# A change to a kernel

A Trainium2 kernel in raw Bass. Each change is traced through the code before it is run; then its result is given, and at the end why.

## The inputs

From the reference program:

~~~python
D_MODEL = 1024
BATCH = 1
SEQ = 256
DEPTH = 2
HEAD_DIM = 64
N_HEADS = 4
MIX_WIDTH = N_HEADS * HEAD_DIM
N_BRANCH = 4
NORM_EPS = 1e-6
MASK_VALUE = -1e30
SB_QBLOCK = 128
RWKV_DECAY_LORA = 64
RWKV_AAA_LORA = 64
RWKV_MV_LORA = 32
RWKV_GATE_LORA = 128
RWKV_GN_EPS = 64e-5
MOBA_BLOCK = 256
MOBA_TOPK = 3
MOBA_QCHUNK = 32
ROPE_THETA = 500000.0
ROPE_DIM = HEAD_DIM // 4
HGRN_CHUNK = 16
D_FF = -(-(8 * D_MODEL) // (3 * 256)) * 256
SB_COLS = 3 * MIX_WIDTH
RWKV_COLS = 3 * MIX_WIDTH + RWKV_DECAY_LORA + RWKV_AAA_LORA + RWKV_GATE_LORA
MOBA_COLS = 3 * MIX_WIDTH
HGRN_COLS = 4 * MIX_WIDTH
SB_OFF = 0
RWKV_OFF = SB_OFF + SB_COLS
MOBA_OFF = RWKV_OFF + RWKV_COLS
HGRN_OFF = MOBA_OFF + MOBA_COLS
GATE_OFF = HGRN_OFF + HGRN_COLS
IN_COLS = GATE_OFF + N_BRANCH * D_MODEL
DEPTH_2 = 1
GRID_W = 64
CTX_LEN = 256
MLA_HEADS = 8
QK_NOPE = 128
QK_ROPE = 64
V_DIM = 128
Q_LORA = 384
KV_LORA = 256
ROPE_BASE = 10000.0
ROPE_PAIRS = QK_ROPE // 4
Q_BLOCK = 128
ML_HEADS = 4
def setup_inputs(seed=0):
    out = dict(first_inputs(seed))
    for name, value in second_inputs(seed + 1).items():
        if name != "x":
            out[name + "_2"] = value
    return out
def setup_inputs(seed=0):
    import zlib
    import numpy as np
    out = dict(_drawn_inputs(seed))
    spreads = {}
    factors = {'rwkv_k_k': 5.491,
     'rwkv_gn_w': 5.96,
     'rwkv_gn_b': 6.034,
     'rwkv_v0': 5.82,
     'hgrn_gn_g': 6.109,
     'final_g': 2.674,
     'ctx_2': 3.308,
     'b_mod_2': 3.99,
     'norm1_2': 8.0,
     'q_norm_2': 8.0,
     'w_uq_2': 3.894,
     'kv_norm_2': 8.0,
     'conv_b_2': 8.0,
     'ml_norm_2': 8.0,
     'ml_skip_2': 8.0,
     'norm2_2': 8.0,
     'final_norm_2': 2.803}
    for name, (base, spread) in spreads.items():
        noise = np.random.default_rng([zlib.crc32(name.encode()), seed]).standard_normal(out[name].shape)
        drawn = base * np.exp(spread * noise) if base else spread * noise
        out[name] = jnp.asarray(drawn.astype(out[name].dtype))
    for name, factor in factors.items():
        out[name] = (out[name] * factor).astype(out[name].dtype)
    return out
~~~

## The kernel

This version passes the check below. Parts that the changes do not touch are left out, as marked.

~~~python
from contextlib import ExitStack
import numpy as np
import concourse.bass as bass
from concourse import mybir
ALU = mybir.AluOpType
ACT = mybir.ActivationFunctionType
F32 = mybir.dt.float32
I32 = mybir.dt.int32
U32 = mybir.dt.uint32
AX = mybir.AxisListType.X
L = 2
DFF = 2816
# ... lines 13 to 17 left out
IN1 = 7680
IN2 = 4800
SLOT = 4096
NSLOT = 3
MORE = 6
LOWER = 2
EARLY, LATE = 1856, 144
def constants():
# ... lines 26 to 28 left out
    parts = {}
# ... lines 30 to 53 left out
    ch = np.arange(128) % 64
# ... lines 55 to 121 left out
class Line:
# ... lines 123 to 129 left out
    def mark(self, *names):
        for name in names:
            assert not self.final or self.table[name] == (self.sem, self.n), name
            self.table[name] = (self.sem, self.n)
    def wait_ge(self, *names):
        for name in names:
            if name is None or (not self.final and name not in self.table):
                continue
            self.wait_at(*self.table[name])
# ... lines 139 to 145 left out
    def tt(self, out, x, y, op):
        self.own()
        return self.e.tensor_tensor(out, x, y, op)
# ... lines 149 to 153 left out
    def stt(self, out, x, s, y, op0, op1):
        self.own()
        return self.e.scalar_tensor_tensor(out=out, in0=x, scalar=s, in1=y, op0=op0, op1=op1)
# ... lines 157 to 168 left out
    def act(self, out, x, f, scale=1.0, bias=None, accum=None):
# ... lines 170 to 175 left out
        return self.e.activation(out, x, f, scale=scale, **kw)
    def group(self, out, pairs, first=True, end=True):
        n = len(pairs)
        for i, (l, r) in enumerate(pairs):
            ins = self.e.matmul(out, l, r, start=first and i == 0, stop=end and i == n - 1)
        return ins
    def group3(self, out, parts, first=True, end=True):
        return self.group(out, [(fr(l), fr(r)) for wh, wl, xh, xl in parts
                                for l, r in ((wh, xh), (wh, xl), (wl, xh))], first, end)
class Counted:
    def then_inc(self, sem, n):
        return self
class Counter:
    def wait_ge(self, sem, value):
        return Counted()
# ... lines 191 to 197 left out
def fr(ap):
    return ap.bitcast(mybir.dt.float32r)
def mix(mixers, fill, plan, rest=True):
# ... lines 201 to 210 left out
class Space:
    pass
def build(nc, a, outs, coff, ooff, ocols):
    with ExitStack() as ctx:
        sem = lambda n: ctx.enter_context(nc.semaphore(n))
        s_pe, s_v, s_a = sem("s_pe_results"), sem("s_v_results"), sem("s_a_results")
        s_g = sem("s_g_results")
        s_first, s_cst0, s_par, s_cst2, s_ctx, s_out = (sem("s_first_loads"), sem("s_cst0"), sem("s_parameters"),
                                                        sem("s_cst2"), sem("s_ctx"), sem("s_out"))
# ... lines 220 to 226 stand in the diff
        low = ctx.enter_context(nc.sbuf_tensor("low", [128, LOW], F32))
        with nc.sbuf_tensor("high", [128, RLEN], F32) as high:
            pass
        rarena = ctx.enter_context(nc.sbuf_tensor("rarena", [128, RLEN], mybir.dt.float32r))
        banks = [ctx.enter_context(nc.psum_tensor(f"ps{i}", [128, 512], F32)) for i in range(8)]
        slots = [ring[:, i, :] for i in range(NSLOT)]
        slots += [high[:, RLEN - (i + 1) * SLOT:RLEN - i * SLOT] for i in range(MORE)]
        slots += [low[:, LOW - (i + 1) * SLOT:LOW - i * SLOT] for i in range(LOWER)]
        place = {"top": 0, "rtop": 0}
# ... lines 236 to 243 left out
        def alloc(*shape):
            n = int(np.prod(shape))
            o = place["top"]
            if o < LOW < o + n:
                o = LOW
            place["top"] = o + n
            assert place["top"] <= ARENA, (place["top"], ARENA)
            return shaped(low[:, o:o + n] if o < LOW else high[:, o - LOW:o - LOW + n], shape)
# ... lines 252 to 261 left out
        def ralloc_low(*shape):
            o = place["top"] - LOW
            place["top"] += int(np.prod(shape))
            return shaped(rarena[:, o:o + int(np.prod(shape))].bitcast(F32), shape)
# ... lines 266 to 271 left out
        def pc(key, i=0, n=1):
            return col[:, ooff[key] + i:ooff[key] + i + n]
        misc = lambda i: c("misc")[:, i:i + 1]
        flat = lambda z: z.rearrange("p a b -> p (a b)")
        halves = lambda z, n=2: z.rearrange("p (a n) -> p a n", a=n)
        x = alloc(8, 256)
        mod = alloc(48, 2)
        cc = alloc(8, 2)
        late = alloc(LATE)
# ... lines 281 to 301 left out
        top_p = place["top"]
        B = Space()
        B.mg = alloc(8, 256)
        B.xg = B.mg
        B.gates = alloc(8, 256)
        ys = [alloc(2, 256) for _ in range(3)]
# ... lines 308 to 313 stand in the diff
        B.mqk = alloc(4, 256)
        B.mv = alloc(2, 256)
        B.hq = alloc(2, 256)
        B.hf = alloc(2, 256)
        B.hi = alloc(2, 256)
        B.hg = alloc(2, 256)
# ... lines 320 to 338 stand in the diff
        R.ec = alloc(2, 256)
        R.ene = alloc(4, 256)
# ... lines 341 to 346 stand in the diff
        R.Lm = alloc(8, 128)
        R.Lq = R.Lm.rearrange("p (j q) n -> p j q n", q=2)
        R.D = flat(R.rp)[:, 0:1024].rearrange("p (a n) -> p a n", a=8)
        R.DT = flat(R.rp)[:, 1024:2048].rearrange("p (a n) -> p a n", a=8)
# ... lines 351 to 356 stand in the diff
        free_to(mark)
        gx = [B.gates] + [alloc(8, 256) for _ in range(2)]
        H = Space()
        H.key = alloc(2, 256)
        H.lf = alloc(2, 256)
        H.qd = alloc(2, 256)
        H.ST = alloc(8, 128)
        H.STt = alloc(4, 128)
        H.y = alloc(2, 256)
        H.tmp = alloc(2, 256)
        H.st = alloc(2, 8)
        K = Space()
        K.az = alloc(4, 384)
        K.lk = alloc(4, 384)
        M = Space()
# ... lines 372 to 377 left out
        F.tmp, F.up, F.rs = alloc(2, 512), alloc(512), alloc(256)
        F.sq = B.gates
        F.buf = [ralloc(2, 2048) for _ in range(3)]
        F.hh, F.hl = ralloc(8, 256), ralloc(8, 256)
# ... lines 382 to 400 left out
        T.R, T.rs1, T.qrs, T.krs = T.sgz[:, 3, :], T.sgz[:, 4, :], T.sgz[:, 0, :], flat(T.sgz[:, 1:3, :])
# ... lines 402 to 407 left out
        T.buf = [ralloc_low(2, 2048) for _ in range(3)]
# ... lines 409 to 424 left out
        T.g3 = alloc(512)
# ... lines 426 to 454 left out
        E.sq = flat(E.xs).rearrange("p (a n) -> p a n", a=4)
# ... lines 456 to 458 left out
        E.rs = alloc(2, 3)
# ... lines 460 to 471 left out
        E.SG = halves(low[:, top_2 - 256:top_2 + 768])
# ... lines 473 to 475 left out
        E.y = flat(E.hid)
        E.g2b, E.fb = flat(E.SG), flat(E.Sm)
        E.ot = halves(flat(x))
# ... lines 479 to 487 stand in the diff
        RP = [6, 7, 4, 5, 2, 3, 0, 1]
        EARLY_STEPS = ((4, 6), (4, 5, 6, 7))
        hc = [(hd, t) for t in range(2) for hd in range(4)]
# ... lines 491 to 505 left out
        TJOBS = []
        for nm, c0, w, N in IN2:
            for s0 in range(0, w, 512):
                parts = [(o, min(256, w - o)) for o in range(s0, min(w, s0 + 512), 256)]
# ... lines 510 to 526 left out
        def sync_program(S):
            turn = {"n": 0}
            held, landed = {}, {}
            def load(name, *pieces, at=None):
# ... lines 531 to 534 left out
                S.wait_ge(held.get(i))
                for view, src in pieces:
                    S.e.dma_start(view(slots[i]), src).then_inc(s_slot[i], 16)
                    landed[i] = landed.get(i, 0) + 16
                table[name] = (s_slot[i], landed[i])
                slot_of[name] = i
# ... lines 541 to 556 stand in the diff
            def branch(l, n):
                load(f"{l}b{n}", (lambda t: t[:, 0:2048], a["w_branch"][l, n]))
            def none(n):
                for _ in range(n):
# ... lines 561 to 563 left out
            for l in range(L):
                for c0, w in RP_LOADS:
                    columns(f"{l}w{c0}", a["w_in"][l], 8, c0, w)
                    if l == 0 and c0 == RP_LOADS[0][0]:
                        S.e.dma_start(cst0[:, :], a["cst0"]).then_inc(s_cst0, 16)
                if l == 0:
# ... lines 570 to 576 stand in the diff
                for n in (0, 2, 3):
                    branch(l, n)
                for half in range(2):
                    columns(f"{l}o{half}", a["w_out"][l], 8, 512 * half, 512)
                for m, j in enumerate(FJOBS):
# ... lines 582 to 618 left out
        def tensor_program(PE):
# ... lines 620 to 623 left out
            def take_bank(i, made, release):
                PE.wait_ge(freed.get(i))
# ... lines 626 to 637 left out
            def one(out, l, r):
                return PE.e.matmul(out, l, r, start=True, stop=True)
            def sums(name, sq, n, N, kind="m"):
# ... lines 641 to 671 stand in the diff
                    b = take_bank(5, f"mod{g3}.ps", f"mod{g3}.row")
                    for kq in range(4):
                        w = wslot(f"mod{g3}{kq}").rearrange("p (k j n) -> p k j n", k=2, j=4)
                        PE.wait_ge(f"mod{g3}{kq}")
                        for k in range(2):
                            for j in range(4):
                                ins = PE.e.matmul(b[32 * j:32 * j + 2, :], cc[:, 2 * kq + k, :], w[:, k, j, :],
                                                  start=kq == 0 and k == 0, stop=kq == 3 and k == 1)
                        ins.then_inc(*PE(f"mod{g3}{kq}.used"))
# ... lines 681 to 683 left out
                    PE.wait_ge(f"mod{g3}.row")
                    b = take_bank(5, f"mod{g3}.t", f"mod{g3}.out")
                    transposes([(b[:, 128 * i:128 * i + 128], mrow[:, 128 * i:128 * i + 128])
                                for i in range(4)]).then_inc(*PE(f"mod{g3}.t"))
                    yield
            def rwkv(l):
                PE.wait_ge(f"{l}th", f"{l}th1")
# ... lines 691 to 693 left out
                ins.then_inc(*PE(f"{l}lw.ps"))
# ... lines 695 to 697 left out
                ins.then_inc(*PE(f"{l}av.ps"))
                yield
                PE.wait_ge(f"{l}sg")
# ... lines 701 to 705 left out
                if l:
                    PE.wait_ge(f"{l}p5")
                    b = take("m", f"{l}vv.ps", f"{l}vv")
                    PE.group(b[0:32, 0:256], [(v1r[:, i, :], R.v[:, i, :]) for i in range(2)]).then_inc(
                        *PE(f"{l}vv.ps"))
                    yield
                    PE.wait_ge(f"{l}vv")
# ... lines 713 to 715 left out
                    ins.then_inc(*PE(f"{l}vg.ps"))
# ... lines 717 to 726 left out
                PE.wait_ge(f"{l}lw")
# ... lines 728 to 782 left out
                for t in range(2):
                    if t:
                        PE.wait_ge(f"{l}S")
                    for q in range(2):
                        b = take("m", f"{l}W{t}{q}.ps", f"{l}W{t}{q}")
                        for i in range(2):
                            hd, po, n = 2 * i + q, 64 * q, 4 * t + 2 * i + q
                            prs = [(R.M4[:, n, 256:384], R.Vt[:, t, 64 * hd:64 * hd + 64])]
# ... lines 791 to 802 left out
                    for q in range(2):
                        b = take("m", f"{l}y{t}{q}.ps", f"{l}y{t}{q}")
                        for i in range(2):
                            hd, po, n = 2 * i + q, 64 * q, 4 * t + 2 * i + q
                            prs = [(R.M4[:, n, 128:256], R.U[:, 64 * hd:64 * hd + 64]),
# ... lines 808 to 932 left out
            def hgrn_out(l):
                PE.wait_ge(f"{l}hl71")
                b = take("m", f"{l}hy.ps", f"{l}hy")
                for t in range(2):
                    for hd in range(4):
                        prs = [(H.ST[:, at_(hd, t), :], B.hi[:, t, 64 * hd:64 * hd + 64])]
# ... lines 939 to 966 left out
            def ffn(l):
# ... lines 968 to 970 left out
                for m, j in enumerate(FJOBS):
                    if m == 1:
                        sums(f"{l}n2", F.sq, 1, 256)
                    if l == 1 and m == 24:
                        PE.wait_ge("cn.sq")
                        b = take_bank(4, "cn.ss", "cn.ln")
                        PE.group(b[:, 0:256], [(ones, T.ymla[:, i, :]) for i in range(8)]).then_inc(*PE("cn.ss"))
                    kn = fwidth(j) // (256 if j[0] == "f" else 512)
                    bf = F.buf[m % 3]
                    wh, wl = (halves(bf[:, q, 0:fwidth(j)], kn) for q in range(2))
# ... lines 981 to 1010 left out
            for l in range(L):
                pool["m"], pool["p"] = [0, 1, 2, 3, 4], [5, 6, 7]
                rw = rwkv(l)
                for n, i in enumerate(RP):
                    c0, w = next(z for z in RP_LOADS if z[0] <= 768 + 128 * i)
                    ld = f"{l}w{c0}"
# ... lines 1017 to 1021 left out
                    PE.wait_ge(ld)
# ... lines 1023 to 1027 left out
                    ins.then_inc(*PE(f"{l}rp{i}.ps"))
                    if n in (1, 3, 7):
                        PE.mark(f"{ld}.used")
                    if n in EARLY_STEPS[l]:
# ... lines 1032 to 1039 stand in the diff
                branch(l, 1)
                mix([hgrn(l), stick(l), moba(l)], fill, MX_PLAN)
                branch(l, 0, hgrn_out, 1)
                branch(l, 2, hgrn_turned)
                branch(l, 3)
                for half in range(2):
                    w = halves(wslot(f"{l}o{half}")[:, 0:4096], 8)
# ... lines 1047 to 1057 left out
            def columns_of(m, part):
                nm, ld, z, o, n, N, end = TJOBS[m]
                wh, wl = (halves(tbuf(m)[:, q, 0:8 * n], 8) for q in range(2))
# ... lines 1061 to 1127 left out
            def gates2():
                PE.wait_ge("hx7")
                for nm, c0, o in GATES2:
                    w = halves(wslot(f"t{nm}{o}")[:, 0:4096], 8)
                    PE.wait_ge(f"t{nm}{o}")
                    for m in range(4):
                        i = o // 128 + m
                        b = take("p", f"{nm}{i}.ps", f"{nm}{i}")
                        prs = [(w[:, k, 128 * m:128 * m + 128], T.hx[:, k, :]) for k in range(8)]
# ... lines 1137 to 1218 left out
            fill = [gates2()]
# ... lines 1220 to 1406 left out
        def scalar_program(A):
            Exp, Ln, Copy, Tanh = ACT.Exp, ACT.Ln, ACT.Copy, ACT.Tanh
            def take_copy(out, z):
                return A.act(out, z, Copy)
            def squares(name, sq, src, D):
                A.act(sq, src, ACT.Square, scale=float(D) ** -0.5).then_inc(*A(f"{name}.sq"))
            def inverse_root(name, rs, eps=misc(1)):
                A.wait_ge(f"{name}.ss")
                A.act(rs, ps(f"{name}.ss")[:, 0:rs.shape[1]], Ln, bias=eps).then_inc(*A(f"{name}.ln"))
                A.act(rs, rs, Exp, scale=-0.5).then_inc(*A(f"{name}.rs"))
            def evict(l, nm, i, out, f=Copy, scale=1.0, bias=None, name=None):
                A.wait_ge(f"{l}{nm}{i}.ps")
                A.act(out, ps(f"{l}{nm}{i}.ps")[:, 0:256], f, scale=scale, bias=bias).then_inc(
                    *A(name or f"{l}{nm}{i}.out"))
            def input_unit(l, nm, i):
                if nm == "hq":
                    if i < 2:
                        evict(l, nm, i, B.hq[:, i, :])
                    else:
                        evict(l, nm, i, B.hf[:, i - 2, :], Exp, scale=-1.0)
                if nm == "hg":
                    if i < 2:
                        evict(l, nm, i, B.hi[:, i, :])
                    else:
                        evict(l, nm, i, B.hg[:, i - 2, :], Tanh, scale=0.5, name=f"{l}{nm}{i}.th")
                if nm == "sq":
                    evict(l, nm, i, B.sqk[:, i, :], scale=0.125 if i < 2 else 1.0)
                if nm == "sv":
                    evict(l, nm, i, B.sv[:, i, :])
                if nm == "mq":
# ... lines 1437 to 1455 stand in the diff
            def modulation():
                for g3 in range(3):
                    yield from none(3)
                    A.wait_ge(f"mod{g3}.ps", "mrow")
                    for j in range(4):
                        take_copy(mrow[32 * j:32 * j + 2, :], ps(f"mod{g3}.ps")[32 * j:32 * j + 2, :]).then_inc(*A())
                    A.mark(f"mod{g3}.row")
                    yield
                    yield
            def rwkv(l):
                A.wait_ge(f"{l}p6")
                A.act(R.th[0:64, :], R.p[0:64, 6, :], Tanh).then_inc(*A(f"{l}th"))
                A.wait_ge(f"{l}lw.ps")
                A.act(R.lw, v2(ps(f"{l}lw.ps")), Tanh, scale=0.5).then_inc(*A(f"{l}lw.out"))
                A.wait_ge(f"{l}av.ps", "ha0")
# ... lines 1471 to 1475 left out
                A.act(R.sg, R.p[:, 7, :], Tanh, scale=0.5).then_inc(*A(f"{l}sg.out"))
# ... lines 1477 to 1480 left out
                if l:
                    yield
                    A.wait_ge(f"{l}vg.ps")
# ... lines 1484 to 1493 left out
                if l == 0:
                    A.act(lb[:, 1, :], dl, ACT.Sigmoid).then_inc(*A("lb"))
                    for z, k_ in enumerate(("c_2", "c_ctx_2")):
                        A.act(cc[:, :, z], pc(k_, 0, 8), Exp, scale=-1.0).then_inc(*A(f"cc{z}"))
# ... lines 1498 to 1551 left out
            def high_part(name, out, z):
                take_copy(fr(out), z).then_inc(*A(name))
            def split(l, m):
                j = FJOBS[m]
                A.wait_ge(fname(l, j), f"{l}s{m - 3}.used" if m > 2 else None)
                high_part(f"{l}sh{m}", F.buf[m % 3][:, 0, 0:fwidth(j)],
                          wslot(fname(l, j))[:, foff(j):foff(j) + fwidth(j)])
            def split2(m):
                nm, ld, z, o, n, N, end = TJOBS[m]
                A.wait_ge(ld, tused(m - 3))
                high_part(f"tsh{m}", tbuf(m)[:, 0, 0:8 * n], wslot(ld)[:, 2048 * z:2048 * z + 8 * n])
            def context(m):
# ... lines 1564 to 1568 left out
                if 26 <= m < 30:
                    for i in (2 * m - 52, 2 * m - 51):
                        A.wait_ge(f"cn.t{i}")
                        A.act(fr(T.hc[:, 0, 0, i, :]), T.ymla[:, i, :], ACT.Identity, bias=mod[:, i, 1:2]).then_inc(
# ... lines 1573 to 1598 left out
            def begin(l, i, name):
                A.wait_ge(name)
                A.act(B.xg[:, i, :], x[:, i, :], Copy, scale=pc(("norm1_g", l), i)).then_inc(*A(f"{l}xg{i}"))
                A.act(B.gates[:, i, :], x[:, i, :], ACT.Square, scale=1.0 / 32).then_inc(*A(f"{l}n1.sq{i}"))
            A.wait_at(s_first, 32)
            for l in range(L):
                if l == 0:
                    for i in range(4, 8):
                        A.act(B.xg[:, i, :], x[:, i, :], Copy, scale=pc(("norm1_g", 0), i)).then_inc(*A(f"0xg{i}"))
                    squares("0n1", B.gates, x, 1024)
                inverse_root(f"{l}n1", B.rs)
                if l == 0:
# ... lines 1611 to 1619 stand in the diff
                A.wait_ge(f"{l}mg")
                if l == 1:
                    A.e.dma_start(flat(T.ctxT), a["ctx"]).then_inc(s_ctx, 16)
# ... lines 1623 to 1626 left out
                for i in range(8):
                    A.wait_ge(f"{l}xo{i}")
                    A.act(fr(F.hh[:, i, :]), x[:, i, :], Copy, scale=pc(("norm2_g", l), i)).then_inc(*A(f"{l}n2.hi{i}"))
                    A.act(F.sq[:, i, :], x[:, i, :], ACT.Square, scale=1.0 / 32).then_inc(*A(f"{l}n2.sq{i}"))
# ... lines 1631 to 1635 left out
            for i in range(8):
                A.wait_ge(f"1x{i}")
                A.act(T.m1sq[:, i, :], x[:, i, :], ACT.Square, scale=1.0 / 32).then_inc(*A(f"fin.sq{i}"))
            inverse_root("z1", T.R, misc(3))
            for i in range(8):
                A.wait_ge(f"ln.t{i}")
                A.act(fr(T.hc[:, 1, 0, i, :]), T.ymla[:, i, :], ACT.Identity, bias=mod[:, i, 0:1]).then_inc(*A())
                A.act(T.hx[:, i, :], T.ymla[:, i, :], ACT.Identity, bias=mod[:, i, 0:1]).then_inc(*A(f"hx{i}"))
            inverse_root("fin", T.rs1)
            def xm_out(lo):
                for i in (lo, lo + 1):
                    A.wait_ge(f"xm{i}.ps", "gate_rows.used")
# ... lines 1648 to 1730 left out
            fill = [gates2()]
# ... lines 1732 to 1797 left out
            for g_ in range(4):
                A.wait_ge(f"e{g_}gate7.used", "bi2")
                for ch in range(2):
                    A.act(E.hid[:, ch, :], ps(f"eg{g_}{ch}.ps"), ACT.Silu).then_inc(*A(f"eg{g_}{ch}"))
                if g_ == 0:
# ... lines 1803 to 1805 left out
                    for hh in range(2):
                        A.wait_ge(f"g2b{hh}.ps")
                        take_copy(E.g2b[:, 512 * hh:512 * hh + 512], ps(f"g2b{hh}.ps")).then_inc(*A(f"g2b{hh}"))
# ... lines 1809 to 1825 left out
        def vector_program(V):
            mul, add, sub, big = ALU.mult, ALU.add, ALU.subtract, ALU.max
            def scaled(name, dst, src, n, gcol, rs, g2=None, shift=None):
                V.wait_ge(f"{name}.rs")
                for i in range(n):
                    V.stt(dst[:, i, :], src[:, i, :], gcol[:, i:i + 1], rs, mul, mul).then_inc(*V())
                    if shift is not None:
                        V.ts(dst[:, i, :], dst[:, i, :], g2[:, i:i + 1], mul, shift[:, i:i + 1], add).then_inc(*V())
# ... lines 1834 to 1838 left out
            def late(n, done):
                for i in range(n):
                    yield
                    if i:
                        done(i - 1)
                    yield
                done(n - 1)
            def none(n):
                for _ in range(n):
                    yield
            def input_unit(l, nm, i):
                if nm == "hg" and i > 1:
                    hg = B.hg[:, i - 2, :]
# ... lines 1852 to 1859 stand in the diff
                    V.wait_ge(f"mod{g3}.t")
                    tv = ps(f"mod{g3}.t")[:, :].rearrange("p (i j z) -> p i j z", i=4, j=4)[:, :, :, 0:2]
                    for j in range(4):
                        m0 = 4 * (4 * g3 + j)
                        V.tt(mod[:, m0:m0 + 4, :], tv[:, :, j, :],
                             pc("b_mod_2", m0, 4).unsqueeze(2).to_broadcast([128, 4, 2]), add).then_inc(*V())
# ... lines 1866 to 1878 left out
            def normed(name, y, st):
                V.wait_ge(f"{name}rs")
                V.tt(by_head(y), by_head(y), over_head(st[:, 1, :]), mul).then_inc(*V(f"{name}n"))
            def rwkv(l):
                V.wait_ge(f"{l}lw.out")
                V.ts(R.lw, R.lw, -EM05 / 2, mul, -EM05 / 2, add).then_inc(*V(f"{l}lw"))
                V.wait_ge(f"{l}sg.out")
                V.ts(R.sg, R.sg, 0.5, mul, 0.5, add).then_inc(*V(f"{l}sg"))
                V.ts(R.av, R.av, 0.5, mul, 0.5, add).then_inc(*V())
# ... lines 1888 to 1891 left out
                else:
                    V.wait_ge(f"{l}vv.ps")
                    V.cp(R.vv[0:32, :], ps(f"{l}vv.ps")[0:32, 0:256]).then_inc(*V(f"{l}vv"))
                    yield
                    yield
                    V.tt(R.dv, vfirst, R.v, sub).then_inc(*V())
                    V.wait_ge(f"{l}vg")
                    V.stt(R.dv, R.vg, 1.0, R.dv, add, mul).then_inc(*V())
                    V.stt(R.v, R.dv, 0.5, R.v, mul, add).then_inc(*V(f"{l}v"))
                for i in range(2):
                    V.ts(R.kk[:, i, :], R.k[:, i, :], pc(("rwkv_k_k", l), i), mul).then_inc(*V())
                V.tt(R.t1, R.kk, R.kk, mul).then_inc(*V(f"{l}kk2"))
# ... lines 1904 to 1907 left out
                V.tt(R.kk, R.kk, R.t1, mul).then_inc(*V())
                for i in range(2):
                    V.ts(R.t1[:, i, :], R.av[:, i, :], pc(("rwkv_k_a", l), i), mul, oka[:, l, i:i + 1], add).then_inc(*V())
                V.tt(R.k, R.k, R.t1, mul).then_inc(*V())
                for i in range(2):
                    V.stt(R.t1[:, i, :], R.r[:, i, :], pc(("rwkv_r_k", l), i), R.k[:, i, :], mul, mul).then_inc(*V())
# ... lines 1914 to 2088 left out
            def low_part(out, z, high_, *names):
                V.tt(fr(out), z, high_, sub).then_inc(*V(*names))
# ... lines 2091 to 2098 left out
            def split2(m):
                nm, ld, z, o, n, N, end = TJOBS[m]
# ... lines 2101 to 2142 left out
            def ffn(l):
                rsb = F.rs.unsqueeze(1).to_broadcast([128, 2, 256])
                def read_out(m):
                    j = FJOBS[m]
                    if j[0] == "f":
                        ch, z = j[1], j[2]
                        V.wait_ge(f"{l}f{ch}.{z}.ps", f"{l}n2.rs")
# ... lines 2150 to 2163 left out
                for m, j in enumerate(FJOBS):
# ... lines 2165 to 2176 left out
                    if j[0] == "d" and j[1][1] == 2 and j[2] == 4:
                        half = j[1][0]
                        for i in range(4):
# ... lines 2180 to 2182 left out
                            if l == 1:
                                V.stt(fin_sq[:, 4 * half + i, :], xi, z_col[:, 4 * half + i:4 * half + i + 1], xi, mul,
                                      mul).then_inc(*V(f"z1.sq{4 * half + i}"))
            V.wait_at(s_first, 32)
            V.tt(dl, pc(("hgrn_lb_logits", 1), 0, 2), pc(("hgrn_lb_logits", 0), 0, 2), sub).then_inc(*V("dl"))
            def prepared():
# ... lines 2189 to 2192 left out
                V.ts(hv0, pc("rwkv_v0", 0, 2), 0.5, mul).then_inc(*V())
                for l in range(L):
                    V.ts(hgn[:, l, :], pc(("hgrn_gn_g", l), 0, 2), 0.5, mul).then_inc(*V())
                V.memset(mrow, 0.0).then_inc(*V("mrow"))
                for z, k_ in enumerate(("c_2", "c_ctx_2")):
                    V.wait_ge(f"cc{z}")
                    one_plus_inverse(cc[:, :, z])
                    V.tt(cc[:, :, z], cc[:, :, z], pc(k_, 0, 8), mul).then_inc(*V())
                V.mark("cc")
            for l in range(L):
                if l == 0:
                    V.tt(B.xg[:, 0:4, :], x[:, 0:4, :], pc(("norm1_g", 0), 0, 4).unsqueeze(2).to_broadcast([128, 4, 256]),
                         mul).then_inc(*V("0xg0", "0xg1", "0xg2", "0xg3"))
                V.wait_ge(f"{l}n1.rs")
# ... lines 2207 to 2214 stand in the diff
                    V.stt(R.p[:, i, :], R.p[:, i, :], pc(("rwkv_mu", l), i), R.rp[:, i, 1:257], mul, add).then_inc(
                        *V(f"{l}p{i}"))
                    if l == 0 and n == 1:
                        for z in range(L):
                            V.ts(ha0[:, z, :], pc(("rwkv_a0", z), 0, 2), 0.5, mul).then_inc(*V())
                            V.ts(oka[:, z, :], pc(("rwkv_k_a", z), 0, 2), -1.0, mul, 1.0, add).then_inc(*V())
# ... lines 2221 to 2223 left out
                def forget_gates():
                    if l == 0:
                        prepared()
                    for i in range(2):
                        yield from none(2)
                        V.wait_ge(f"{l}hq{2 + i}.out")
# ... lines 2230 to 2238 left out
                    V.tt(H.qd, B.hq, H.lf, mul).then_inc(*V(f"{l}hE0"))
                    yield from none(16)
                fill = [proj(l), forget_gates(), none(64)]
# ... lines 2242 to 2249 left out
                for i in range(8):
                    V.wait_ge(f"{l}xo{i}.ps")
                    V.stt(x[:, i, :], ps(f"{l}xo{i}.ps")[:, 0:256], 0.5, x[:, i, :], mul, add).then_inc(*V(f"{l}xo{i}"))
                    V.wait_ge(f"{l}n2.hi{i}")
                    V.stt(fr(F.hl[:, i, :]), x[:, i, :], pc(("norm2_g", l), i), F.hh[:, i, :], mul, sub).then_inc(
# ... lines 2255 to 2259 left out
            V.wait_ge("z1.rs")
# ... lines 2261 to 2263 left out
            for i in range(8):
                V.stt(T.ymla[:, i, :], x[:, i, :], gain_x[:, i:i + 1], T.R, mul, mul).then_inc(*V(f"ln.t{i}"))
# ... lines 2266 to 2337 left out
                V.cp(T.g3, ps("g3.ps")).then_inc(*V("g3"))
# ... lines 2339 to 2374 left out
            fill = [gates2()]
# ... lines 2376 to 2435 left out
            for lo, hi_ in ((0, 4), (4, 5), (5, 6), (6, 7), (7, 8)):
# ... lines 2437 to 2440 left out
                for i in range(lo, hi_):
                    sq = E.sq[:, i if i < 4 else 1, :]
# ... lines 2443 to 2457 left out
            V.recip(E.rs[:, :, 0], E.rs[:, :, 2]).then_inc(*V())
            V.tt(E.aff, E.aff, each(E.rs[:, :, 0]), mul).then_inc(*V())
# ... lines 2460 to 2495 left out
            for g_ in range(4):
                V.wait_ge(f"e{g_}up7.used", f"eg{g_}1")
# ... lines 2498 to 2502 left out
                V.wait_ge(f"e{g_}down7.used", "g2b1")
# ... lines 2504 to 2507 left out
            for t in range(2):
# ... lines 2509 to 2511 left out
                V.recip(E.sr[:, t, 0:1], E.sr[:, t, 3:4]).then_inc(*V())
                for ch in range(2):
                    o = slice(512 * ch, 512 * ch + 512)
# ... lines 2515 to 2520 stand in the diff
                    G.tt(sq[:, 0, :], sq[:, 0, :], sq[:, i, :], ALU.add).then_inc(*G())
                G.mark(f"{name}.fold")
            G.wait_ge("0n1.sq")
# ... lines 2524 to 2531 stand in the diff
        for final in (False, True):
            if not final:
                for name, s, program in (("pe", s_pe, tensor_program), ("a", s_a, scalar_program),
# ... lines 2535 to 2549 left out
        def _(e):
            start("sp", e, s_out, sync_program)
        @block.scalar
        def _(e):
            start("a", e, s_a, scalar_program)
        @block.vector
        def _(e):
            start("v", e, s_v, vector_program)
        @block.gpsimd
        def _(e):
            start("g", e, s_g, pool_program)
        @block.tensor
        def _(e):
# ... lines 2563 to 2575 left out
def column_blocks(v, widths):
    v = np.asarray(v)
    ends = np.cumsum(widths)
    return np.concatenate([rows_on_partitions(v[:, e - w:e], v.shape[0] // 128) for e, w in zip(ends, widths)], 1)
# ... lines 2580 to 2586 stand in the diff
                                        for nm in ("w_ffn_gate", "w_ffn_up")], 1) for ch in range(11)] for l in range(L)]
    out["w_ffn_down"] = [[np.concatenate([rows_on_partitions(w["w_ffn_down"][l][1024 * kc:1024 * kc + 1024,
                                                                                512 * half:512 * half + 512],
                                                             8 if kc < 2 else 6) for kc in range(3)], 1)
                          for half in range(2)] for l in range(L)]
    out["w_mod_2"] = [[rows_on_partitions(inputs["w_mod_2"][0][256 * kq:256 * kq + 256, 2048 * g3:2048 * g3 + 2048], 2)
# ... lines 2593 to 2601 left out
    for nm in ("gate", "up", "down"):
# ... lines 2603 to 2625 left out
    for z, nm in enumerate(("w_qblk_2", "w_kblk_2")):
# ... lines 2627 to 2668 left out
~~~

## The check

Each version is built for the chip and then run in the instruction-level simulator with its race detector on. The run must end, and the outputs must be finite and agree with the reference within bounds. A version can fail by a data race, a semaphore race, a deadlock, NaN or inf, wrong values, a read of memory that it has not written, or a refusal by the build. The simulator fills memory that was never written with NaN and refuses most reads of bytes that still belong to an earlier tile.

## Change 1, to the kernel above

~~~diff
--- before.py
+++ after.py
@@ -220,7 +220,9 @@
         s_slot = [sem(f"s_slot{i}_landed") for i in range(NSLOT + MORE + LOWER)]
         cst0 = ctx.enter_context(nc.sbuf_tensor("cst0", list(a["cst0"].shape), F32))
         col = ctx.enter_context(nc.sbuf_tensor("col", [128, ocols], F32))
-        ring = ctx.enter_context(nc.sbuf_tensor("ring", [128, NSLOT, SLOT], F32))
+        with nc.sbuf_tensor("ring", [128, NSLOT, SLOT], F32) as ring:
+            pass
+        rring = ctx.enter_context(nc.sbuf_tensor("rring", [128, NSLOT, SLOT], mybir.dt.float32r))
         ARENA = 43232
         LOW = 15456
         RLEN = ARENA - LOW
@@ -308,6 +310,8 @@
         ys = [ys[0], ys[0], ys[1], ys[2]]
         B.rs = alloc(256)
         B.h = alloc(8, 256)
+        place["top"] -= 8 * 256
+        B.hl, B.hh = ralloc_low(8, 256), ralloc_low(8, 256)
         B.tm = alloc(2, 256)
         B.sqk = alloc(4, 256)
         B.sv = alloc(2, 256)
@@ -320,19 +324,13 @@
         mark = place["top"]
         R = Space()
         R.rp = alloc(8, 257)
-        R.p = alloc(8, 256)
-        R.r, R.k, R.v = R.p[:, 0:2, :], R.p[:, 2:4, :], R.p[:, 4:6, :]
-        R.th = alloc(256)
-        R.lw = alloc(2, 256)
-        R.av = alloc(2, 256)
-        R.sg = alloc(256)
-        R.g = alloc(2, 256)
         R.M4 = alloc(8, 512)
         mm_ = flat(R.M4)
-        R.vv = mm_[:, 0:256]
-        R.vg = halves(mm_[:, 256:768])
-        R.dv = halves(mm_[:, 768:1280])
-        R.kk = alloc(2, 256)
+        R.p = mm_[:, 0:2048].rearrange("p (i n) -> p i n", i=8)
+        R.r, R.k, R.v = R.p[:, 0:2, :], R.p[:, 2:4, :], R.p[:, 4:6, :]
+        R.th, R.sg = mm_[:, 2048:2304], mm_[:, 2304:2560]
+        R.lw, R.av, R.kk = (halves(mm_[:, o:o + 512]) for o in (2560, 3072, 3584))
+        R.g = alloc(2, 256)
         R.t1 = alloc(2, 256)
         R.t2 = alloc(2, 256)
         R.bo = alloc(2, 256)
@@ -341,6 +339,7 @@
         R.en, R.ee = R.ene[:, 0:2, :], R.ene[:, 2:4, :]
         R.AR = alloc(2, 2, 2, 128)
         R.KB = alloc(2, 2, 256)
+        R.vg, R.dv = R.KB[:, 0, :, :], R.KB[:, 1, :, :]
         R.em = alloc(2, 2)
         R.Vt = alloc(2, 256)
         R.KBt = alloc(2, 256)
@@ -351,6 +350,7 @@
         R.X = flat(R.ene).rearrange("p (a n) -> p a n", a=8)
         R.S = alloc(2, 2, 64)
         R.Wt = alloc(256)
+        R.vv = R.Wt
         R.U = alloc(256)
         R.y = alloc(2, 256)
         R.st = alloc(2, 8)
@@ -479,9 +479,15 @@
         table, slot_of, bank_of = {}, {}, {}
         ps = lambda name: banks[bank_of.get(name, 0)][:, :]
         wslot = lambda name: slots[slot_of.get(name, 0)]
-        IN1 = [("hq", 2560, 512, "cccc"), ("hg", 3072, 512, "01cc"), ("sq", 0, 512, "cccc"), ("sv", 512, 256, "01"),
-               ("mq", 1792, 512, "cccc"), ("mv", 2304, 256, "01")]
-        gate_col = lambda n, ch: 3584 + 1024 * n + 512 * ch
+        IN1 = [("hq", 2560, "cccc"), ("hg", 3072, "01cc"), ("sq", 0, "cccc"), ("sv", 512, "01"), ("mq", 1792, "cccc"),
+               ("mv", 2304, "01")]
+        GATES = [(f"g{n}{ch}", 3584 + 1024 * n + 512 * ch, "cccc") for n in (1, 0, 2, 3) for ch in range(2)]
+        UNITS = [(nm, i, kind, c0 + 256 * (i // 2), i % 2) for nm, c0, kinds in IN1 + GATES for i, kind in enumerate(kinds)]
+        raw_part = lambda ld: halves(wslot(ld)[:, 0:2048], 8)
+        rslot = lambda ld: rring[:, slot_of.get(ld, 0), :].bitcast(F32)
+        low_weights = lambda ld: halves(rslot(ld)[:, 0:2048], 8)
+        high_weights = lambda ld: halves(rslot(ld)[:, 2048:4096], 8)
+        unit_columns = lambda z: slice(128 * z, 128 * z + 128)
         at_ = lambda hd, t: 4 * (hd % 2) + 2 * (hd // 2) + t
         hchunks = [(2 * i + q, t) for i in range(2) for t in range(2) for q in range(2)]
         RP_LOADS = [(1536, 256), (1280, 256), (768, 512)]
@@ -541,16 +547,12 @@
                 held[i] = f"{name}.used"
             def columns(name, view, k, c0, w):
                 load(name, (lambda t: t[:, 0:k * w], view[:, k * c0:k * (c0 + w)]))
-            def units(l, c0, w, n):
-                columns(f"{l}w{c0}", a["w_in"][l], 8, c0, w)
-                for _ in range(n):
-                    yield
-                    yield
-            def proj(l):
-                for nm, c0, w, parts in IN1:
-                    yield from units(l, c0, w, len(parts))
-            def gate(l, n, ch):
-                yield from units(l, gate_col(n, ch), 512, 4)
+            def units(l):
+                for nm, i, kind, c0, z in UNITS:
+                    if z == 0:
+                        columns(f"{l}w{c0}", a["w_in"][l], 8, c0, 256)
+                    yield
+                    yield
             def modulation_part(n):
                 g3, kq = n // 4, n % 4
                 load(f"mod{g3}{kq}", (lambda t: t, a["w_mod_2"][g3, kq]))
@@ -570,7 +572,7 @@
                     S.e.dma_start(early, a["early"]).then_inc(s_par, 16)
                     S.e.dma_start(late, a["late"]).then_inc(s_par, 16)
                     table["par"] = (s_par, 32)
-                fill = [proj(l)] + [gate(l, n, ch) for n in (1, 0, 2, 3) for ch in range(2)]
+                fill = [units(l)]
                 mix([none(RW_STEPS)], fill, RW_PLAN, False)
                 branch(l, 1)
                 mix([none(HG_STEPS), none(SB_STEPS), none(MO_STEPS)], fill, MX_PLAN)
@@ -641,31 +643,23 @@
                 PE.wait_ge(f"{name}.fold" if n == 1 else f"{name}.sq")
                 b = take(kind, f"{name}.ss", f"{name}.ln")
                 PE.group(b[:, 0:N], [(ones, sq[:, i, :]) for i in range(n)]).then_inc(*PE(f"{name}.ss"))
-            def units(l, nm, c0, w, parts):
-                wt = halves(wslot(f"{l}w{c0}")[:, 0:8 * w], 8)
-                PE.wait_ge(f"{l}w{c0}")
-                o = 0
-                for i, kind in enumerate(parts):
+            def units(l):
+                for u, (nm, i, kind, c0, z) in enumerate(UNITS):
+                    wl, wh = low_weights(f"{l}w{c0}"), high_weights(f"{l}w{c0}")
+                    PE.wait_ge(f"{l}u{u}.lo" if kind == "c" else f"{l}u{u + 1 - z}.lo")
                     b = take("p", f"{l}{nm}{i}.ps", f"{l}{nm}{i}.out")
                     if kind == "c":
-                        out = b[:, 0:256]
-                        prs = [(wt[:, j, o:o + 128], B.h[:, j, :]) for j in range(8)]
-                        o += 128
+                        o = unit_columns(z)
+                        prs = [(wh[:, j, o], wl[:, j, o], B.hh[:, j, :], B.hl[:, j, :]) for j in range(8)]
                     else:
-                        t = int(kind)
-                        out = b[:, 0:256]
-                        prs = [(B.h[:, j, 128 * t:128 * t + 128], wt[:, j, o:o + 256]) for j in range(8)]
-                        o += 256 if t == 1 else 0
-                    PE.group(out, prs[0:4], end=False)
-                    yield
-                    PE.group(out, prs[4:8], first=False).then_inc(*PE(f"{l}{nm}{i}.ps"))
-                    yield
-                PE.mark(f"{l}w{c0}.used")
-            def proj(l):
-                for nm, c0, w, parts in IN1:
-                    yield from units(l, nm, c0, w, parts)
-            def gate(l, n, ch):
-                yield from units(l, f"g{n}{ch}", gate_col(n, ch), 512, "cccc")
+                        o = unit_columns(int(kind))
+                        prs = [(B.hh[:, j, o], B.hl[:, j, o], wh[:, j, :], wl[:, j, :]) for j in range(8)]
+                    PE.group3(b[:, 0:256], prs[0:4], end=False)
+                    yield
+                    PE.group3(b[:, 0:256], prs[4:8], first=False).then_inc(*PE(f"{l}{nm}{i}.ps"))
+                    if z:
+                        PE.mark(f"{l}w{c0}.used")
+                    yield
             def modulation():
                 PE.wait_ge("cc")
                 for g3 in range(3):
@@ -1032,8 +1026,8 @@
                         if l == 0:
                             PE.wait_ge("par")
                         next(rw)
-                PE.wait_ge(f"{l}h7")
-                fill = [proj(l)] + [gate(l, n, ch) for n in (1, 0, 2, 3) for ch in range(2)]
+                PE.wait_ge(f"{l}h7.lo")
+                fill = [units(l)]
                 for _ in range(2):
                     next(fill[0])
                 mix([rw], fill, [RW_PLAN[0] - 2] + RW_PLAN[1:], False)
@@ -1437,19 +1431,32 @@
                     evict(l, nm, i, B.mqk[:, i, :], scale=0.125 if i < 2 else 1.0)
                 if nm == "mv":
                     evict(l, nm, i, B.mv[:, i, :])
-            def late(n, done):
-                for i in range(n):
-                    yield
-                    if i:
-                        done(i - 1)
-                    yield
-                done(n - 1)
-            def proj(l):
-                for nm, c0, w, parts in IN1:
-                    yield from late(len(parts), lambda i, nm=nm: input_unit(l, nm, i))
-            def gate(l, n, ch):
+            def gate_unit(l, nm, i):
+                n, ch = int(nm[1]), int(nm[2])
                 buf = B.mg if n == 1 else gx[max(n - 1, 0)]
-                yield from late(4, lambda i: evict(l, f"g{n}{ch}", i, buf[:, 4 * ch + i, :], Tanh, scale=0.5))
+                evict(l, nm, i, buf[:, 4 * ch + i, :], Tanh, scale=0.5)
+            def rounded(l, u):
+                nm, i, kind, c0, z = UNITS[u]
+                A.wait_ge(f"{l}w{c0}")
+                o = unit_columns(z)
+                high_part(f"{l}u{u}.hi", high_weights(f"{l}w{c0}")[:, :, o], raw_part(f"{l}w{c0}")[:, :, o])
+            def rounded_ahead(l, u):
+                kind, z = UNITS[u][2], UNITS[u][4]
+                if kind == "c":
+                    rounded(l, u)
+                elif z == 0:
+                    rounded(l, u)
+                    rounded(l, u + 1)
+            def units(l):
+                for u in range(len(UNITS)):
+                    yield
+                    if u:
+                        nm, i = UNITS[u - 1][0:2]
+                        (gate_unit if nm[0:2] in ("g0", "g1", "g2", "g3") else input_unit)(l, nm, i)
+                    if u + 2 < len(UNITS):
+                        rounded_ahead(l, u + 2)
+                    yield
+                gate_unit(l, *UNITS[-1][0:2])
             def none(n):
                 for _ in range(n):
                     yield
@@ -1611,9 +1618,13 @@
                     A.wait_ge("par", "dl")
                 rw = rwkv(l)
                 for n in range(8):
+                    A.wait_ge(f"{l}h{n}")
+                    high_part(f"{l}h{n}.hi", B.hh[:, n, :], B.h[:, n, :])
                     if n in EARLY_STEPS[l]:
                         next(rw)
-                fill = [proj(l)] + [gate(l, n, ch) for n in (1, 0, 2, 3) for ch in range(2)]
+                rounded(l, 0)
+                rounded(l, 1)
+                fill = [units(l)]
                 mix([rw], fill, RW_PLAN, False)
                 A.wait_ge(f"{l}ys1")
                 mix([hgrn(l), stick(l), moba(l)], fill, MX_PLAN)
@@ -1852,8 +1863,8 @@
                     V.wait_ge(f"{l}hg{i}.th")
                     V.stt(hg, hg, 1.0, ps(f"{l}hg{i}.ps")[:, 0:256], add, mul).then_inc(*V(f"{l}hg{i}.out"))
             def proj(l):
-                for nm, c0, w, parts in IN1[:2]:
-                    yield from late(len(parts), lambda i, nm=nm: input_unit(l, nm, i))
+                for nm, c0, kinds in IN1[:2]:
+                    yield from late(len(kinds), lambda i, nm=nm: input_unit(l, nm, i))
             def modulation():
                 for g3 in range(3):
                     yield from none(4)
@@ -2207,8 +2218,16 @@
                 V.memset(R.rp[:, :, 0:1], 0.0).then_inc(*V())
                 V.memset(R.th[64:65, :], 1.0).then_inc(*V(f"{l}th1"))
                 rw = rwkv(l)
+                def normed_tile(n):
+                    V.stt(B.h[:, n, :], x[:, n, :], pc(("norm1_g", l), n), B.rs, mul, mul).then_inc(*V(f"{l}h{n}"))
+                def low_tile(n):
+                    V.wait_ge(f"{l}h{n}.hi")
+                    low_part(B.hl[:, n, :], B.h[:, n, :], B.hh[:, n, :], f"{l}h{n}.lo")
+                normed_tile(0)
                 for n, i in enumerate(RP):
-                    V.stt(B.h[:, n, :], x[:, n, :], pc(("norm1_g", l), n), B.rs, mul, mul).then_inc(*V(f"{l}h{n}"))
+                    if n < 7:
+                        normed_tile(n + 1)
+                    low_tile(n)
                     V.wait_ge(f"{l}rp{i}.ps")
                     V.tt(R.rp[:, i, 1:257], ps(f"{l}rp{i}.ps")[:, 0:256], B.rs, mul).then_inc(*V(f"{l}rp{i}"))
                     V.tt(R.p[:, i, :], R.rp[:, i, 0:256], R.rp[:, i, 1:257], sub).then_inc(*V())
@@ -2515,6 +2534,12 @@
                     V.stt(E.ot[:, t, o], banks[4 + 2 * t + ch][:, :], E.sr[:, t, 0:1], E.fb[:, o], mul, mul).then_inc(*V())
                 V.mark(f"out{t}")
         def pool_program(G):
+            def units(l):
+                for u, (nm, i, kind, c0, z) in enumerate(UNITS):
+                    G.wait_ge(f"{l}u{u}.hi")
+                    raw, o = raw_part(f"{l}w{c0}"), unit_columns(z)
+                    G.tt(fr(low_weights(f"{l}w{c0}")[:, :, o]), raw[:, :, o], high_weights(f"{l}w{c0}")[:, :, o], ALU.subtract).then_inc(
+                        *G(f"{l}u{u}.lo"))
             def folded(name, sq):
                 for i in range(1, 8):
                     G.wait_ge(f"{name}.sq{i - 1}", f"{name}.sq{i}")
@@ -2524,8 +2549,10 @@
             for w in (4, 2, 1):
                 G.tt(B.gates[:, 0:w, :], B.gates[:, 0:w, :], B.gates[:, w:2 * w, :], ALU.add).then_inc(*G())
             G.mark("0n1.fold")
+            units(0)
             folded("0n2", F.sq)
             folded("1n1", B.gates)
+            units(1)
             folded("1n2", F.sq)
             folded("z1", fin_sq)
             folded("fin", T.m1sq)
@@ -2580,7 +2607,7 @@
 def pack_weights(inputs):
     w = {n: np.asarray(inputs[n]) for n in ("w_in", "w_branch", "w_out", "w_ffn_gate", "w_ffn_up", "w_ffn_down")}
     out = {}
-    out["w_in"] = [column_blocks(w["w_in"][l], [512, 256, 512, 256, 256, 512, 256] + 10 * [512]) for l in range(L)]
+    out["w_in"] = [column_blocks(w["w_in"][l], [256, 256, 256, 512] + 25 * [256]) for l in range(L)]
     out["w_branch"] = [[rows_on_partitions(w["w_branch"][l, n], 2) for n in range(4)] for l in range(L)]
     out["w_out"] = [column_blocks(w["w_out"][l], [512, 512]) for l in range(L)]
     out["w_ffn_up"] = [[np.concatenate([rows_on_partitions(w[nm][l][:, 256 * ch:256 * ch + 256], 8)
~~~

### Trace

1. The diff in order.
 - `ring` is allocated, closed, and replaced by `rring` (float32r, same shape).
 - `B.hl` and `B.hh` come from `ralloc_low`; `B.hl` starts where `B.h` starts.
 - `R.p`, th, sg, lw, av, kk become views of `R.M4`. vg and dv move to `R.KB`, and vv to `R.Wt`.
 - `IN1` becomes triples. `GATES`, `UNITS` and the slot views are new.
 - Sync loads 256 columns per unit pair. PE uses `group3`, waits on `u{u}.lo`, and waits on `h7.lo`.
 - ScalarE rounds weights and h, VectorE makes h's low part, and Pool makes the weights' low part.
 - `w_in` is packed in 256-wide blocks.

2. Packing. The old widths sum to 2560 + 5120 = 7680. The new ones are 256+256+256+512 = 1280, plus 25·256 = 6400, again 7680. The starts needed by `RP_LOADS`, 768 (512 wide), 1280 and 1536, are all block starts. Units start at 2560, 2816, 3072, 3328, 0, 256, 512, 1792, 2048, 2304, then 3584 upward in 256s, and each is a block start. Names such as `0w2560` do not clash with the RP names.

3. Unit count. 4+4+4+2+4+2 = 20, plus 32 gate units, gives 52. Sync, PE and ScalarE each yield twice per unit, 104 in all. PE's two early `next(fill[0])` calls are balanced by `RW_PLAN[0] - 2`. The last eviction is `gate_unit(l, *UNITS[-1][0:2])`. For `"g10"`, `int(nm[1])` is 1 and `int(nm[2])` is 0, so `B.mg` is chosen as before.

4. Slot layout. Raw weights are 8·256 = 2048 floats. `low_weights` covers the same 2048 floats with the same (8,256) view, and `high_weights` covers 2048:4096. Does Pool destroy raw columns someone still needs? `G.wait_ge(f"{l}u{u}.hi")` follows ScalarE's read of those columns. The other unit uses the other 128 columns, and Pool's output pattern is exactly its raw input. No foreign column is touched.

5. Could the high half be written while the slot's former tenant is still read? ScalarE waits for the DMA, and the DMA was issued after `S.wait_ge(held.get(i))`, the former tenant's `.used`. The new `.used` is marked after the z=1 unit's completing matmul. PE had waited for both `.lo` values by then, so Pool and ScalarE are finished too. PE completes matmuls in order, which covers the z=0 unit.

6. The "01" kinds. Unit hg0 has z=0 and reads all 256 columns, so it needs both parts. It waits for `u{u + 1 - z}` = u5 when u=4; hg1 also waits for u5. `rounded_ahead` rounds u and u+1 at z=0, and its z=1 call does nothing. Pool waits u4.hi, then u5.hi. For sv (units 12, 13) and mv (18, 19) z is again 0, 1. Every unit is rounded once.

7. Ring progress. At unit u ScalarE wants block (u+2)//2, whose slot belonged to the load three earlier. Trip u=0 wants block 1, u=4 wants block 3, which needs block 0 used (units 0 and 1), already required by the eviction of earlier units. The last lookahead is u=49 for unit 51. At the phase edge `branch(l, 1)` sits between blocks. It takes the slot of a finished block, and the next block takes that of the one before the current, whose units PE has issued. No cycle shows. The slot choice is left out; `rring` has only three slots, and the views need an index below 3. High slots begin at arena float 43232 − 24576 = 18656, inside the live B area, so ring slots are the consistent choice here.

8. The h pipeline. V issues `normed_tile(0)`, then per trip `normed_tile(n + 1)`, `low_tile(n)`, and the wait on rp. ScalarE waits h{n}, writes hh{n}, then may step rwkv. At n=4, can ScalarE block V? V's `low_tile(4)` needs h4.hi, issued before `next(rw)`. ScalarE's step needs `lw.ps`, which PE issues after th, and th needs only p6 from trip 0. `low_tile(5)` comes later and is then reachable. In layer 1, vg.ps needs vv from V. If V steps at the same n, its step precedes `low_tile(n + 1)`, so no loop forms. V's stepping line is not printed.

9. `B.hl` lies on `B.h`. This needs the top at `B.h`'s start to be at least LOW. `alloc` moves a straddling tensor to LOW, and subtracting 2048 restores exactly its start. From x through late is 2304, and mg, gates, ys and rs add 5888, leaving 7264 to reach 15456. The intervening allocations are left out, so the start cannot be proved. `low_part` writes its own input tile after `.hi`, elementwise in place. PE reads only after `h7.lo`.

10. R aliases inside M4: p 0:2048, th 2048:2304, sg :2560, lw :3072, av :3584, kk :4096, exactly 4096 and disjoint. The last readers of r, k, kk feed AR and KB, which are products' inputs, so they precede the M4 results. Does v survive to its transpose and bonus? Those lines are left out. vg and dv in KB are consumed by `R.v` before k is finalised, hence before KB can be formed. vv in Wt is read by PE before any W result. The 1.0 row of th at partition 64 is written after the new th address is chosen, under the same name.

11. H over R. Relative to mark, H.key begins at 4096, lf at 4608, qd at 5120. M4 is now 2056:6152; it was 6152:10248. Thus `forget_gates` writing `H.lf` and `H.qd` would hit t=1 matrices if it ran before rwkv's last PE reads. It follows 16 fill steps, and `RW_PLAN` is left out. This is an open exposure, not a shown fault.

12. Space. B.h to mark is 9728, so mark is 25184 if h starts at LOW. gx 4096, H 4112 and K 3072 reach 36464, leaving 6768 for M, whose size is left out. R is about 15100, ending near 40300 of 43232, net smaller than before.

13. Operands. Pool's inputs and output are SBUF, never PSUM, as the Trainium skill's PSUM page requires. All float32r operands are written through `fr`: hh and high weights by ScalarE, hl by V, low weights by Pool. `group3` starts on the first half and stops on the second, three products per pair, in one bank. The closed-and-replaced `ring` copies the `high`/`rarena` pattern with equal size.

14. Weighing. The printed synchronisation closes everywhere. The riskiest new access is Pool's in-place low part, closed by the `.hi` wait and PE's `.lo` wait. What remains is aliasing: M4 under H, or v's late use, which would appear as a data race. The forecast is a pass with that reservation.

Verdict before the run: it passes the check (chance of passing: 63 in 100).

### Result

The version failed with a data race.

~~~text
RaceCondition: Single-core race (core 0)
READ(high) without proper synchronization with prior op WRITE(high) which is DVE instruction #105, but this READ is only synchronized with DVE instructions through #104.
Prior Instruction I-2977 : DVE TensorScalarPtr wait:S[s_v_results]>=104 out=[dt.float32@high_set+14592:[[27776, 128], [1, 256]]] in=[dt.float32@high_set+8960:[[27776, 128], [1, 256]], dt.float32@low_set+9160:[[15456, 128], [1, 1]], dt.float32@low_set+9156:[[15456, 128], [1, 1]]] op0=AluOpType.mult reverse0=False op1=AluOpType.add reverse1=False apply_transpose=False is_tensor_scalar_addr=False is_scalar_tensor_tensor=False is_tensor_tensor_scan=False negate_second_output=False  update:S[s_v_results]++1
Current Instruction I-6723 :  PE Matmult out=[dt.float32@ps1_set:[[512, 128], [1, 128]]] in=[dt.float32@high_set+11008:[[27776, 128], [1, 128]], dt.float32@high_set+14600:[[27776, 128], [1, 128]]] start_tensor_calc=True stop_tensor_calc=True tile_size=(128, 128) tile_position=(0, 0) 
~~~

## Trying a fix

Step 11 found this exposure. DVE #105 writes `H.key[:, 1, :]` at high+14592, from `B.hf[:, 1, :]` at 8960. With the mark at 10240, `R.M4` starts at 12296, so PE's read at 14600 is `M4[:, 4, 256:384]`. Forget-gate outputs need bytes outside R.

~~~diff
--- before.py
+++ after.py
@@ -322,4 +322,8 @@
         B.hi = alloc(2, 256)
         B.hg = alloc(2, 256)
+        H = Space()
+        H.key = alloc(2, 256)
+        H.lf = alloc(2, 256)
+        H.qd = alloc(2, 256)
         mark = place["top"]
         R = Space()
@@ -357,8 +361,4 @@
         free_to(mark)
         gx = [B.gates] + [alloc(8, 256) for _ in range(2)]
-        H = Space()
-        H.key = alloc(2, 256)
-        H.lf = alloc(2, 256)
-        H.qd = alloc(2, 256)
         H.ST = alloc(8, 128)
         H.STt = alloc(4, 128)
~~~

`H.key`, `H.lf` and `H.qd` now lie below the mark, so no R tensor shares their bytes. The mark rises by 1536 to arena float 27232; R takes 15132 and ends at 42364, under 43232. `H.ST` and everything after it keep their addresses. What remains is `gx` over `R.rp` and the start of `R.M4`, safe only if those gate evictions follow rwkv, and v's late use inside `R.M4`. Both rest on left-out lines. Chance of passing: 70 in 100.

The patched version passed the check.

The run confirms that moving `H.key`, `H.lf` and `H.qd` out of R cures this fault, though it was not run on a chip. The aliases stay; 1536 shared floats are given up. "With the mark at 10240" is false: `alloc` moves the third `ys` tile to LOW, so the mark is 10496, `R.M4` starts at 12552, the tile is `H.key[:, 0, :]`, its source is `B.hf[:, 0, :]`, and the read is `M4[:, 4, 0:128]`. The patched mark is arena float 27488; R ends at 42620. The try's list of what remains also omits `H.ST` and the tiles after it, which still lie over R; their order against rwkv's last reads rests on left-out lines too.

## Why change 1 failed

A tile written by `fill` work may take the bytes of a live rwkv operand only if the write is ordered after that operand's last reader, by a wait or an explicit drain of its own or through a chain of waits. The printed wait in `forget_gates()`, `V.wait_ge(f"{l}hq{2 + i}.out")`, reaches at most the matmuls that TensorE ran up to and including that unit's own, and the read in the message is not among them.

Before the change, the three tiles lay over the end of `R.p`, then `R.th`, `R.lw`, `R.av` and `R.sg`. `R.M4` began at 6152 from `mark`, beyond them.

A chip is exposed too: the Trainium skill's architecture page says engines synchronise only through semaphores, and unsynced access to the same memory is a real hazard. Matrix values can be replaced by key values.

The trace in hindsight. Step 11 reached the place and stopped. It computed "M4 is now 2056:6152" and "H.key begins at 4096", then called the result "an open exposure, not a shown fault". It listed `H.lf` and `H.qd` as the endangered writes and left out `H.key`, the tile in the message.

It left open whether fill steps put `forget_gates()` after rwkv's last matrix read. `fill` is there to run between rwkv's steps, and a step count on VectorE is no wait on PE. The step had the old offsets as well ("it was 6152:10248"), which show that the old map kept `R.M4` clear of all three tiles. What it lacked was a search for a wait that orders the new overlap.

Step 14's "The printed synchronisation closes everywhere" therefore contradicts step 11. It did name `M4 under H` as a possible data race.

Step 9's doubt is answered by the message: `B.h` starts 768 floats above LOW. Step 14's other doubt, the late use of v, is not shown as a fault by any run; the patched version keeps that aliasing and passes.

To carry over. When a change moves a buffer inside a region reused after `free_to(mark)`, recompute the offsets of the tiles on the other side of the overlay. For every new overlap with a tile written by interleaved fill work while the old buffer is live, find what orders that write after the old buffer's last reader: a semaphore wait or an explicit drain, direct or through a chain of waits.
